# A change to a kernel

A Trainium2 kernel in raw Bass. Each change is traced through the code before it is run; then its result is given, and at the end why.

## The inputs

From the reference program:

~~~python
D_MODEL = 1024
BATCH = 1
SEQ = 512
DEPTH = 1
DEC_BATCH = 8
DEC_SEQ = 1
PAST_LEN = 1024
PAGE_SIZE = 128
D_RNN = D_MODEL
LRU_BLOCKS = 16
LRU_BW = D_RNN // LRU_BLOCKS
CONV_W = 4
LRU_C = 8.0
N_HEADS = 8
HEAD_DIM = 64
N_KV = 2
GROUP = N_HEADS // N_KV
D_Q = N_HEADS * HEAD_DIM
D_KV = N_KV * HEAD_DIM
ROPE_DIM = HEAD_DIM // 4
ROPE_THETA = 500000.0
CMP_LEN = 32
CMP_STRIDE = 16
CMP_HID = 256
SLC_BLOCK = 64
N_SEL = 16
WINDOW = 512
Q_BLOCK = 64
N_EXPERTS = 32
TOP_K = 4
D_FF = D_MODEL
SWIGLU_LIMIT = 7.0
SWIGLU_ALPHA = 1.702
EPS = 1e-6
NEG = -1e30
BIG = 1e30
kernel_name = 'hawk_nsa_moe_step'
~~~

The reference program's inputs, by name, type and shape:

~~~text
x_prompt: float32 [1, 512, 1024]
x_sample: float32 [8, 1, 1024]
page_table: int32 [8, 8]
cache_k_cmp: float32 [1, 80, 128, 2, 64]
cache_v_cmp: float32 [1, 80, 128, 2, 64]
cache_k_slc: float32 [1, 80, 128, 2, 64]
cache_v_slc: float32 [1, 80, 128, 2, 64]
cache_k_win: float32 [1, 8, 512, 2, 64]
cache_v_win: float32 [1, 8, 512, 2, 64]
state_h: float32 [1, 8, 1024]
state_conv: float32 [1, 8, 3, 1024]
g_mix: float32 [1, 1024]
w_in: float32 [1, 1024, 5400]
conv_w: float32 [1, 4, 1024]
conv_b: float32 [1, 1024]
lru_wa: float32 [1, 16, 64, 64]
lru_ba: float32 [1, 16, 64]
lru_wx: float32 [1, 16, 64, 64]
lru_bx: float32 [1, 16, 64]
lru_lambda: float32 [1, 1024]
g_q: float32 [1, 64]
g_k_cmp: float32 [1, 64]
g_k_slc: float32 [1, 64]
g_k_win: float32 [1, 64]
cmp_pos_k: float32 [1, 32, 64]
cmp_w1_k: float32 [1, 32, 64, 256]
cmp_w2_k: float32 [1, 256, 64]
cmp_pos_v: float32 [1, 32, 64]
cmp_w1_v: float32 [1, 32, 64, 256]
cmp_w2_v: float32 [1, 256, 64]
w_proj_a: float32 [1, 1024, 1024]
w_proj_b: float32 [1, 512, 1024]
w_out: float32 [1, 1024, 1024]
g_ffn: float32 [1, 1024]
router_w: float32 [1, 1024, 32]
router_b: float32 [1, 32]
exp_w_up: float32 [1, 32, 1024, 2048]
exp_b_up: float32 [1, 32, 2048]
exp_w_down: float32 [1, 32, 1024, 1024]
exp_b_down: float32 [1, 32, 1024]
~~~

## The kernel

This version passes the check below. Parts that the changes do not touch are left out, as marked.

~~~python
from contextlib import ExitStack
import math
import numpy as np
import concourse.bass as bass
from concourse import mybir
ALU = mybir.AluOpType
ACT = mybir.ActivationFunctionType
AX = mybir.AxisListType.X
F32 = mybir.dt.float32
I32 = mybir.dt.int32
U32 = mybir.dt.uint32
P = 128
D = 1024
KD = D // P
NPR = 512
NSA = 8
NT = NPR + NSA
# ... lines 18 to 22 left out
NPG = PAST // PAGE
NPAGES = NSA * NPG
HD = 64
NKV = 2
NG = 4
# ... lines 28 to 32 left out
TC = QC + KVC + 3 * NH
# ... lines 34 to 38 left out
NE = 32
TOPK = 4
RT = 5
RN = NT // RT
SLOTS = 5 * P
# ... lines 44 to 49 left out
SLOT = 4096
NSLOT = 6
SMALL_IN = 32
ROUTER_IN = 80
VC = 3 * NKV * HD
class Steps:
    def __init__(self, eng, own):
        self.eng, self.own, self.n, self.last = eng, own, {}, None
    def __call__(self, ins, sem=None):
        sem = self.own if sem is None else sem
        self.n[id(sem)] = self.n.get(id(sem), 0) + 1
        ins.then_inc(sem, 1)
        self.last = (sem, self.n[id(sem)])
    def settle(self):
        self.eng.wait_ge(*self.last)
# ... lines 65 to 71 left out
def build(nc, d):
    ctx = ExitStack()
    with ctx:
        def sb(name, shape, dt=F32):
            return ctx.enter_context(nc.sbuf_tensor(name, shape, dt))
        def sem(name):
            return ctx.enter_context(nc.semaphore(name))
        ring = sb("ring", [P, NSLOT * SLOT])
        slab = sb("slab", [P, KD * TC])
# ... lines 81 to 85 left out
        oT_st = sb("oT", [P, NG * NT])
# ... lines 87 to 90 left out
        bank = ctx.enter_context(nc.psum_tensor("bank", [P, 8, 512], F32))
# ... lines 92 to 103 left out
        onesm = part(P)
# ... lines 105 to 114 left out
        pagetab = part(NPAGES)
# ... lines 116 to 120 left out
        eps1 = part(1)
        stat = part(32)
        cbias = part(4)
        ovf = part(2)
# ... lines 125 to 139 left out
        def chunk(name, n=1):
            s = slot_of[name]
            return ring[:, s * SLOT:(s + n) * SLOT]
        def w8(name):
            return chunk(name).rearrange("p (k n) -> p k n", k=KD)
        xsq = ring[:, 4 * SLOT:4 * SLOT + KD * NT].rearrange("p (k t) -> p k t", k=KD)
        rstd = ring[:, 4 * SLOT + KD * NT:4 * SLOT + KD * NT + NT]
        wtok = slab[:, :].rearrange("p (k n) -> p k n", k=KD)
        A = slab[:, 0:4 * NT].rearrange("p (m t) -> p m t", m=4)
        V = slab[:, 4 * NT:8 * NT].rearrange("p (m t) -> p m t", m=4)
        IX = slab[:, 8 * NT:12 * NT].rearrange("p (m t) -> p m t", m=4)
        Y = slab[:, 12 * NT:20 * NT].rearrange("p (m t) -> p m t", m=KD)
        gh = slab[:, 0:4096].rearrange("p (v f h c) -> p v f h c", v=2, f=2, h=2)
        p1c = slab[:, 4096:5120].rearrange("p (b c) -> p b c", b=2)
        hrep = slab[:, 5120:5632].rearrange("p (f h r c) -> p f h r c", f=2, h=2, r=4)
        ghp = slab[:, 5632:6144].rearrange("p (v f c) -> p v f c", v=2, f=2)[:, :, :, 0:64]
        ckT = slab[:, 4096:4608]
        cv = slab[:, 4608:5120].rearrange("p (t c) -> p t c", t=4)
        PR = slab[:, 0:2048].rearrange("p (b h k) -> p b h k", b=2, h=2)
        PT = slab[:, 2048:4096].rearrange("p (b h k) -> p b h k", b=2, h=2)
        OA = slab[:, 5120:5632].rearrange("p (g v e) -> p g v e", g=NG, v=NKV)
        qbd = slab[:, 5632:5696]
        qz = slab[:, 5696:6208]
        sqt = oT_st[:, 0:NHN * HD].rearrange("p (h c) -> p h c", h=NHN)
        gain = oT_st[:, NHN * HD:2 * NHN * HD].rearrange("p (h c) -> p h c", h=NHN)
        bd = oT_st[:, 0:2 * KD * P].rearrange("p (x m c) -> p x m c", x=2, m=KD)
# ... lines 166 to 173 left out
        oS = qf[:, 512:576]
        sw = qf[:, 576:576 + 1024]
        sw2 = slab[:, 0:1024]
        sw2o = slab[:, 1024:1088]
# ... lines 178 to 185 stand in the diff
        xr = kvf[:, 1024:1024 + 2048].rearrange("p (b n) -> p b n", b=2)
        lg = kvf[:, 3072:3072 + RT * NE].rearrange("p (t e) -> p t e", t=RT)
        oh = kvf[:, 3232:3232 + 4 * NE].rearrange("p (k e) -> p k e", k=4)
        gd = kvf[:, 3360:3360 + NE]
        gdT = kvf[:, 3392:3392 + P]
        rj = kvf[:, 3520:3520 + 128]
        gffn = qf[:, 0:D]
        bdn = qf[0:NE, D:2 * D]
        rw = oT_st[:, 0:0]
# ... lines 195 to 197 left out
        rbias, iota_e, slot_e, tri = rcon[:, 0:32], rcon[:, 32:64], rcon[:, 64:96], rcon[:, 96:96 + RN]
        tokid = rcon[:, 200:200 + RT].bitcast(I32)
        m4 = qtf[:, 520:520 + RT * NE].rearrange("p (t e) -> p t e", t=RT)
        mx8 = qtf[:, 680:680 + RT * 8].rearrange("p (t k) -> p t k", t=RT)
        ix8 = qtf[:, 720:720 + RT * 8].rearrange("p (t k) -> p t k", t=RT)
        ixf = qtf[:, 760:760 + RT * 4].rearrange("p (t k) -> p t k", t=RT)
        gate = qtf[:, 780:780 + RT * 4].rearrange("p (t k) -> p t k", t=RT)
        rs = qtf[:, 800:832]
        posn = qtf[:, 832:832 + RT * NE].rearrange("p (t e) -> p t e", t=RT)
        dst = qtf[:, 992:992 + RT * 4].rearrange("p (t k) -> p t k", t=RT)
        dsti = qtf[:, 1012:1012 + RT * 4].rearrange("p (t k) -> p t k", t=RT)
        pairs = qtf[:, 1032:1032 + RT * 8].rearrange("p (t k x) -> p t k x", t=RT, k=4)
        ohall = xn[:, 0:2, :].rearrange("p k t -> p (k t)")[:, 0:RT * 4 * NE]\
            .rearrange("p (t k e) -> p t k e", t=RT, k=4)
        bup = xn[:, 2, 0:512].rearrange("p (e c) -> p e c", e=NE)
        GX = [slab[:, b * D:(b + 1) * D] for b in (0, 1)]
        XT = [slab[:, (2 + b) * D:(3 + b) * D].rearrange("p (k t) -> p k t", k=KD) for b in (0, 1)]
        HT = [slab[:, (4 + b) * D:(5 + b) * D].rearrange("p (k t) -> p k t", k=KD) for b in (0, 1)]
        YR = [slab[:, (6 + b) * D:(7 + b) * D] for b in (0, 1)]
        AA = [slab[:, 8192 + b * 512:8704 + b * 512] for b in (0, 1)]
        UU = [slab[:, 9216 + b * 512:9728 + b * 512] for b in (0, 1)]
        SG = [kvf[:, b * 512:(b + 1) * 512] for b in (0, 1)]
        bu2 = [kvf[:, 1024 + b * 16:1040 + b * 16] for b in (0, 1)]
        trow = nc.dram_tensor("token_rows", (NT + P, D), F32).ap()
        table = nc.dram_tensor("slot_table", (NE * SLOTS, 2), I32).ap()
        S = {n: sem(n) for n in """
            pe_steps act_steps dve_steps pool_steps small_in x_in wtok_in page_in gains_in bd_in
# ... lines 225 to 231 stand in the diff
            ga_done pa_done gb_done pb_done sg_ready m_ready
            wo_done router_in xm_ready ss2 rstd2 t_ready t_turned t_copied lg_done ex_in ex_done gd_ready gd_turned
# ... lines 234 to 240 stand in the diff
        for qt in range(QT_N):
            items.append(("cmp", qt, 0, 0))
            items += [("full", qt, b, g) for b in (1, 2) for g in range(NG)]
            items.append(("out", qt, 0, 0))
# ... lines 245 to 253 left out
        frees = {"ar0": (S["ar_done"], 4), "ag0": (S["ag_done"], 4), "ar1": (S["ar_done"], 8), "ag1": (S["ag_done"], 8),
                 "xsk": (S["cs_done"], 4), "w1k": (S["cp_done"], 2), "xsv": (S["cs_done"], 8), "w1v": (S["cp_done"], 4),
# ... lines 256 to 258 left out
                 "wo0": (S["wo_done"], RT), "wo1": (S["wo_done"], RT)}
        owner = {}
        before = {}
        jj = 0
        for name, n in ring_plan():
            sl = [(jj + i) % NSLOT for i in range(n)]
            before[name] = [owner[x] for x in sl if x in owner]
# ... lines 266 to 271 stand in the diff
            for c in range(4):
                sp.dma_start(wtok[:, 2 * c:2 * c + 2, :], d["w_tok"][:, 2 * c:2 * c + 2, :]).then_inc(S["wtok_in"], 16)
            def slots_free(name):
                for other in dict.fromkeys(before[name]):
                    sp.wait_ge(*frees[other])
# ... lines 277 to 288 stand in the diff
            load("ag1", d["w_ch"][3])
            sp.wait_ge(S["page_in"], 16)
# ... lines 291 to 297 stand in the diff
            slots_free("kwin")
            sp.dma_start(chunk("kwin").rearrange("p (n k) -> p n k", n=NSA), d["k_win"])\
                .then_inc(ring_in[slot_of["kwin"]], 16)
            slots_free("vwin")
            for n in range(NSA):
                sp.dma_start(chunk("vwin")[:, n * WIN:(n + 1) * WIN].rearrange("p (t c) -> p t c", t=4),
# ... lines 304 to 315 left out
            def expert_chunk(e, c):
                dst = ring[:, eslot[c] * SLOT:(eslot[c] + 1) * SLOT]
                if c < 4:
                    q = order[c]
                    src = d["w_up"][bass.ds(e * D, D), q * 512:(q + 1) * 512].rearrange("(k p) n -> p k n", p=P)
                    dst = dst.rearrange("p (k n) -> p k n", k=KD)
                else:
                    src = d["w_down"][bass.ds(e * D + (c - 4) * 512, 512), :].rearrange("(f p) n -> p f n", p=P)
                    dst = dst.rearrange("p (f n) -> p f n", f=4)
                sp.dma_start(dst, src).then_inc(ring_in[eslot[c]], 16)
            for c in range(6):
                sp.wait_ge(*frees[owner[eslot[c]]])
                expert_chunk(0, c)
            with sp.Fori(1, NE) as e:
                for c in range(6):
                    sp.wait_ge(S["ring_used"], 6 * e + c - 5)
                    expert_chunk(e, c)
            sp.wait_ge(S["ovf_ready"], 1)
            most = sp.value_load(ovf[0:1, 1:2].bitcast(I32), min_val=0, max_val=NT)
            with sp.If(most > P):
                with sp.Fori(0, NE) as e:
                    for b in range(4):
                        for c in range(6):
                            sp.wait_ge(S["ring_used"], 24 * e + 6 * (NE + b) + c - 5)
                            expert_chunk(e, c)
        @block.tensor
        def _(pe):
            mm = pe.matmul
            def two_halves(pair, lhsT, rhs, first, last):
# ... lines 345 to 352 left out
            for t in range(TT):
# ... lines 354 to 356 left out
                for k in range(KD):
# ... lines 358 to 360 left out
                    for c, (a, b) in enumerate(((0, 512), (512, 1024), (1024, TC))):
                        r = mm(bank[0:m, 3 * (t % 2) + c, 0:b - a], xn[:, k, t * P:t * P + m], wtok[:, k, a:b],
# ... lines 363 to 397 left out
                if m >= 1:
                    block_gates(m - 1)
            block_gates(KD - 1)
# ... lines 401 to 407 stand in the diff
                    for h in range(2):
                        u = 4 * v + 2 * f + h
                        q = u % 3
                        if u >= 3:
                            pe.wait_ge(S["gh_raw"], u - 2)
                        for x in range(2):
                            for l in range(LP):
                                r = mm(bank[:, 2 * q + x, :], w1[:, x, l, f * P:(f + 1) * P], xs[:, :, 2 * l + h, :],
                                       start=l == 0, stop=l == LP - 1)
                        r.then_inc(S["cs_done"], 1)
            def hidden_prompt(v):
                w1 = chunk(("w1k", "w1v")[v]).rearrange("p (x l f) -> p x l f", x=2, l=LP)
                pe.wait_ge(S["xp_ready"], v + 1)
                for f in range(2):
                    if v or f:
                        pe.wait_ge(S["ghp_raw"], 2 * v + f)
                    for x in range(2):
                        for l in range(LP):
                            r = mm(bank[:, 6, 66 * x:66 * x + 66], w1[:, x, l, f * P:(f + 1) * P], xp[:, v, l, :],
# ... lines 427 to 438 left out
            pe.wait_ge(S["w2_in"], 16)
# ... lines 440 to 442 left out
            for x in range(4):
                f, h = divmod(x, 2)
                a, b = pads[h]
                mm(bank[:, 0, :], w2[:, 0, f, a:b], gh[:, 0, f, h, :], start=x == 0, stop=x == 3)
            for x in range(4):
                f, h = divmod(x, 2)
                a, b = pads[h]
                r = mm(bank[:, 1, 0:32], w2[:, 0, f, a:b], ghp[:, 0, f, h * 32:(h + 1) * 32], start=x == 0, stop=x == 3)
# ... lines 451 to 555 left out
            mm(bank[R, 3, 0:64], rmat[R, :], sw[R, 512:576], start=True, stop=True).then_inc(S["smp_pe"], 1)
# ... lines 557 to 561 left out
            pe.wait_ge(S["kslc_in"], 16 * NPAGES)
            for h in range(2):
                for n in range(NSA):
                    r = mm(bank[R, 5 + h, :], qz[:, n * NROW:(n + 1) * NROW], kslc[:, n * PAST + h * 512:n * PAST + (h + 1) * 512],
# ... lines 566 to 568 left out
            kwin = chunk("kwin")
            for n in range(NSA):
                r = mm(bank[R, 7, :], qz[:, n * NROW:(n + 1) * NROW], kwin[:, n * WIN:(n + 1) * WIN],
                       start=n == 0, stop=n == NSA - 1)
            r.then_inc(S["smp_pe"], 1)
            vslc = chunk("vslc", 2).rearrange("p (g c) -> p g c", g=NPAGES)
            vwin = chunk("vwin").rearrange("p (g c) -> p g c", g=NSA * 4)
            for b, (tiles, vals, dve_at) in enumerate(((NPG, vslc, 4), (4, vwin, 6))):
# ... lines 577 to 583 left out
                if b == 0:
                    pe.wait_ge(S["vslc_in"], 16 * NPAGES)
                else:
                    pe.wait_ge(S["vwin_in"], 16 * NSA)
                for n in range(NSA):
                    for t in range(tiles):
                        r = mm(bank[R, 3 + n // 4, (n % 4) * P:(n % 4 + 1) * P], PT[:, 0, 0:2, :].rearrange("p a k -> p (a k)")[:, t * NROW:(t + 1) * NROW],
# ... lines 591 to 595 left out
            for m in range(KD):
                c = slice((m % 4) * P, (m % 4 + 1) * P)
                for x, (name, done, ks) in enumerate((("ga", "ga_done", KD), ("pa", "pa_done", KD),
# ... lines 599 to 606 left out
                            pe.wait_ge(S["m_ready"], m)
                    w = chunk(name)[:, 0:ks * 512].rearrange("p (k n) -> p k n", k=ks)
                    src = {"pa": Y, "pb": oT}.get(name[:2], xn)
                    for k in range(ks):
# ... lines 611 to 661 stand in the diff
                for k in range(KD):
                    r = pe.transpose(bank[:, 6 + k // 4, (k % 4) * P:(k % 4 + 1) * P], GX[par][:, k * P:(k + 1) * P], ident[:, :])
                r.then_inc(S["x_turned"], 1)
            def block_of(n, par, following):
                for c in range(4):
# ... lines 667 to 671 left out
                    for f in range(4):
                        for k in range(KD):
                            r = mm(bank[:, c, f * P:(f + 1) * P], w[:, k, f * P:(f + 1) * P], XT[par][:, k, :],
                                   start=k == 0, stop=k == KD - 1)
                    r.then_inc(S["ring_used"], 1)
                for c in (4, 5):
# ... lines 678 to 682 left out
                        turn_rows(n + 1, 1 - par)
                    w = ring[:, eslot[c] * SLOT:(eslot[c] + 1) * SLOT].rearrange("p (f n) -> p f n", f=4)
                    for f in range(4):
                        for h in range(2):
# ... lines 687 to 694 stand in the diff
            block_of(NE - 2, 0, True)
            block_of(NE - 1, 1, False)
            pe.wait_ge(S["ovf_ready"], 1)
            most = pe.value_load(ovf[0:1, 1:2].bitcast(I32), min_val=0, max_val=NT)
            with pe.If(most > P):
                with pe.Fori(0, NE) as e:
# ... lines 701 to 704 left out
        def _(act):
            fn = act.activation
            mine = Steps(act, S["act_steps"])
            act.wait_ge(S["small_in"], SMALL_IN)
            act.wait_ge(S["lam_ready"], 1)
            fn(lt[:, 1, :], lt[:, 0, :], ACT.Exp, scale=-1.0).then_inc(S["lam_exp"], 1)
            act.wait_ge(S["x_in"], 16)
            for k in range(KD):
                fn(xsq[:, k, :], xn[:, k, :], ACT.Square).then_inc(S["x_squared"], 1)
            act.wait_ge(S["x_summed"], 1)
            fn(split(rstd), halves(3), ACT.Sqrt, scale=1.0 / D, bias=eps1[:, 0:1]).then_inc(S["x_root"], 1)
            for t in range(TT):
# ... lines 717 to 719 left out
                fn(qraw[0:m, t, :], bank[0:m, b, :], ACT.Copy)
                fn(kvraw[0:m, t, 0:512], bank[0:m, b + 1, :], ACT.Copy)
                fn(kvraw[0:m, t, 512:792], bank[0:m, b + 2, 0:280], ACT.Copy).then_inc(S["tok_copied"], 1)
                act.wait_ge(S["ss_ready"], t + 1)
                fn(rsq[0:m, t, :], ssq[0:m, t, :], ACT.Sqrt, scale=1.0 / HD, bias=eps1[0:m, 0:1]).then_inc(S["rs_root"], 1)
            act.wait_ge(S["qk_turned"], 1)
            for g in range(NG):
                fn(qT[:, g, 0:NPR], bank[:, g, :], ACT.Copy)
            fn(qT[:, :, NPR:NT], bank[:, 7, 0:NG * NSA].rearrange("p (g n) -> p g n", g=NG), ACT.Copy)\
                .then_inc(S["qk_act"], 1)
            def gates_of(m):
# ... lines 731 to 734 left out
                fn(split(A[:, j, :]), halves(2), ACT.Tanh, scale=0.5, bias=hb[:, 0, m:m + 1]).then_inc(S["th_ready"], 1)
                act.wait_ge(S["i_done"], m + 1)
                fn(split(IX[:, j, :]), halves(3), ACT.Tanh, scale=0.5, bias=hb[:, 1, m:m + 1]).then_inc(S["ti_ready"], 1)
            def decays(g):
# ... lines 739 to 747 left out
                for j in range(4):
                    act.wait_ge(S["gap_ready"], 4 * g + j + 1)
                    fn(V[:, j, :], V[:, j, :], ACT.Sqrt, scale=0.25).then_inc(S["gap_root"], 1)
            act.wait_ge(S["lam_ready"], 2)
            for m in range(KD):
# ... lines 753 to 759 left out
                fn(xps[:, m, :, 3], bank[:, 1, NPR - HN:HN], ACT.Copy).then_inc(S["ar_copied"], 1)
                act.wait_ge(S["ag_done"], m + 1)
                fn(split(Y[:, m, :]), halves(1), ACT.Gelu_apprx_tanh).then_inc(S["ag_gelu"], 1)
# ... lines 763 to 768 left out
            def part_copies(v):
                for u in range(4 * v, 4 * v + 4):
# ... lines 771 to 775 left out
                    fn(p1c[:, u % 2, :], bank[:, 2 * (u % 3) + 1, :], ACT.Copy).then_inc(S["p1_copied"], 1)
            def prompt_parts(v):
                for f in range(2):
# ... lines 779 to 782 left out
                    fn(p1c[:, 0, 0:66], bank[:, 6, 66:132], ACT.Copy).then_inc(S["pp_copied"], 1)
            def gelus(v):
                act.wait_ge(S["ghp_raw"], 2 * v + 2)
                for f in range(2):
                    bias = cbias[:, 2 * v + f:2 * v + f + 1]
                    fn(ghp[:, v, f, :], ghp[:, v, f, :], ACT.Gelu_apprx_tanh, bias=bias)
                    x = gh[:, v, f, :, :]
                    fn(x, x, ACT.Gelu_apprx_tanh, bias=bias).then_inc(S["gh_gelu"], 1)
# ... lines 791 to 800 left out
            def exponentials(i):
# ... lines 802 to 806 left out
                if kind == "cmp":
                    act.wait_ge(S["att_ce"], n_cmp[i])
                    fn(PR[:, i % 2, 0, 0:256], PR[:, i % 2, 0, 0:256], ACT.Exp, scale=SCALE).then_inc(S["att_cs"], 1)
# ... lines 810 to 812 left out
                for kv in range(NKV):
                    r = fn(PR[:, i % 2, kv, 0:n], bank[:, 2 * (i % 2) + kv, 0:n], ACT.Exp, scale=SCALE,
                           bias=stat[:, 4 * (i % 2) + kv:4 * (i % 2) + kv + 1],
                           accum_out=stat[:, 4 * (i % 2) + 2 + kv:4 * (i % 2) + 3 + kv])
                r.then_inc(S["att_p"], 1)
            def turned(i):
                kind, qt, b, g = items[i]
                act.wait_ge(S["att_pa"], i + 1)
                if kind == "out":
                    fn(oT[:, :, qt * P:(qt + 1) * P], bank[:, 4, :].rearrange("p (g t) -> p g t", g=NG), ACT.Copy)\
# ... lines 823 to 827 left out
                fn(PT[:, i % 2, 0, 0:n], bank[:, 4, 0:n], ACT.Copy).then_inc(S["att_ta"], 1)
# ... lines 829 to 834 left out
            R = slice(0, NROW)
            act.wait_ge(S["smp_max"], 1)
            fn(sw[R, 0:512], sw[R, 0:512], ACT.Exp, scale=SCALE, bias=stat[R, 8:9], accum_out=stat[R, 9:10])\
                .then_inc(S["smp_act"], 1)
            for b in (1, 2):
                act.wait_ge(S["smp_max"], 1 + b)
                fn(stat[R, 12:13], stat[R, 11:12], ACT.Exp, scale=SCALE, bias=stat[R, 8:9])
# ... lines 842 to 846 left out
                fn(out, src, ACT.Exp, scale=SCALE, bias=stat[R, 8:9], accum_out=stat[R, 9:10]).then_inc(S["smp_act"], 1)
            for m in range(KD):
                for x, done in ((0, "ga_done"), (1, "gb_done")):
                    act.wait_ge(S[done], m + 1)
# ... lines 851 to 873 stand in the diff
                act.wait_ge(S["x_turned"], n + 1)
                fn(XT[par][:, :, :], bank[:, 6:8, :].rearrange("p b (k t) -> p (b k) t", k=4), ACT.Copy)\
                    .then_inc(S["xt_ready"], 1)
            def block_of(n, par, following):
                for hf in range(2):
                    act.wait_ge(S["up_read"], 4 * n + 2 * hf + 5)
                    fn(SG[hf], AA[hf], ACT.Sigmoid, scale=ALPHA).then_inc(S["sig_ready"], 1)
# ... lines 881 to 883 left out
                fn(YR[par].rearrange("p (b n) -> p b n", b=2), bank[:, 4:6, :], ACT.Copy, scale=entf[par][:, 1:2])\
                    .then_inc(S["y_scaled"], 1)
            turned_rows(0, 0)
            with act.Fori(0, NE // 2 - 1) as pair:
# ... lines 888 to 891 left out
            act.wait_ge(S["ovf_ready"], 1)
            most = act.value_load(ovf[0:1, 1:2].bitcast(I32), min_val=0, max_val=NT)
            with act.If(most > P):
                with act.Fori(0, NE) as e:
# ... lines 896 to 899 left out
        def _(dve):
            v = nc.vector
            mine = Steps(dve, S["dve_steps"])
            def one(ins, sem=None):
                mine(ins, sem)
                mine.settle()
            one(v.memset(eps1[:, :], EPS))
# ... lines 907 to 1190 left out
            def branch_max(b):
                if b == 0:
                    dve.wait_ge(S["smp_pe"], 4)
                    one(v.tensor_tensor(sw[R, :].rearrange("p (h j k) -> p h j k", h=2, j=8),
                                        bank[R, 5:7, :].rearrange("p h (j k) -> p h j k", j=8),
                                        four.rearrange("p (h j o) -> p h j o", h=2, o=1).to_broadcast([NROW, 2, 8, 64]), ALU.add))
                    one(v.tensor_reduce(stat[R, 10:11], sw[R, :], AX, ALU.max))
                else:
                    dve.wait_ge(S["smp_pe"], 5)
                    one(v.tensor_reduce(stat[R, 10:11], bank[R, 7, 1:WIN], AX, ALU.max))
# ... lines 1201 to 1206 left out
            def branch_out(b, tiles):
# ... lines 1208 to 1216 left out
                one(v.tensor_tensor(x.rearrange("p (b a) e -> p b a e", b=2), bank[R, 3:5, :].rearrange("p b (a e) -> p b a e", e=HD),
                                    sel16[R, :].rearrange("p (b a o) -> p b a o", b=2, o=1).to_broadcast([NROW, 2, 8, HD]), ALU.mult))
                one(v.tensor_reduce(sw2o[R, :], sw2[R, :].rearrange("p (a e) -> p e a", e=HD), AX, ALU.add))
# ... lines 1220 to 1233 left out
            for m in range(KD):
                dve.wait_ge(S["sg_ready"], 2 * m + 1)
                dve.wait_ge(S["pa_done"], m + 1)
                one(v.scalar_tensor_tensor(split(mT[:, m, :]), split(sg[:, 0, :]), 1.0, halves(1), ALU.add, ALU.mult))
                dve.wait_ge(S["sg_ready"], 2 * m + 2)
                dve.wait_ge(S["pb_done"], m + 1)
# ... lines 1240 to 1270 stand in the diff
                one(v.tensor_scalar(gate[N, t, :], ixf[N, t, :], stat[N, 5:6], None, ALU.mult))
                if t >= 1:
                    dve.wait_ge(S["gd_turned"], t)
                one(v.tensor_scalar(gd[N, :], ohall[N, t, 0, :], gate[N, t, 0:1], None, ALU.mult))
# ... lines 1275 to 1295 stand in the diff
                one_bias = bu2[par]
                v.tensor_copy(one_bias, bup[:, bass.ds(e, 1), :].rearrange("p o c -> p (o c)")).then_inc(S["bias_ready"], 1)
                dve.wait_ge(S["bias_ready"], n + 1)
                for hf in range(2):
# ... lines 1300 to 1319 left out
            with dve.Fori(0, NE // 2) as pair:
                block_of(2 * pair, 2 * pair, 0)
                block_of(2 * pair + 1, 2 * pair + 1, 1)
            dve.wait_ge(S["ovf_ready"], 1)
            most = dve.value_load(ovf[0:1, 1:2].bitcast(I32), min_val=0, max_val=NT)
            with dve.If(most > P):
                with dve.Fori(0, NE) as e:
# ... lines 1327 to 1329 left out
        def _(pool):
            dma = pool.dma_start
            dma(small[:, 0:d["small"].shape[1]], d["small"]).then_inc(S["small_in"], 16)
            dma(ident[:, :], d["ident"]).then_inc(S["small_in"], 16)
            dma(pagetab[0:1, :].bitcast(I32), d["pages"]).then_inc(S["page_in"], 16)
            dma(gain.rearrange("p h c -> p (h c)"), d["gains"]).then_inc(S["gains_in"], 16)
            dma(table, d["table0"]).then_inc(S["table_in"], 16)
            dma(trow[NT:NT + P, :], d["zeros"]).then_inc(S["table_in"], 16)
            dma(d["y"][NT:NT + P, :], d["zeros"]).then_inc(S["table_in"], 16)
            dma(d["o_kwin"][:, :, 0:WIN - 1], d["k_win"][:, :, 1:WIN]).then_inc(S["outs_done"], 16)
            dma(d["o_vwin"][:, 0:WIN - 1, :], d["v_win"][:, 1:WIN, :]).then_inc(S["outs_done"], 16)
            pool.wait_ge(S["qk_ready"], TT)
            dma(oT_st[:, 0:2 * KD * P], d["blockw"]).then_inc(S["bd_in"], 16)
            for t in range(TT):
                m = fraction(t)
                dma(d["o_kv"][t * P:t * P + m, :], kvraw[0:m, t, 0:KVC]).then_inc(S["kv_out"], 16)
# ... lines 1346 to 1351 stand in the diff
            dma(d["o_h"], hout).then_inc(S["outs_done"], 16)
            dma(d["o_pconv"], pconv).then_inc(S["outs_done"], 16)
            dma(d["o_sconv"], xps).then_inc(S["outs_done"], 16)
            pool.wait_ge(S["ck_copied"], 1)
            dma(smask[0:NROW, :], d["smask"]).then_inc(S["smask_in"], 16)
            pool.wait_ge(S["smp_dve"], 9)
            dma(gffn[:, :], d["g_ffn"]).then_inc(S["router_in"], 16)
            dma(bdn[:, :], d["b_down"]).then_inc(S["router_in"], 16)
# ... lines 1360 to 1389 stand in the diff
                pool.sem_inc(S["pool_steps"], 1)
                pool.indirect_dma_start(out=GX[par][:, :], out_offset=None, in_=trow[:, :],
                                        in_offset=bass.IndirectOffsetOnAxis(ap=ent[par][:, 0:1].bitcast(U32), axis=0))\
                    .then_inc(S["xg_in"], 16)
            def add_rows(n, par):
                pool.wait_ge(S["y_scaled"], n + 2)
                pool.sem_inc(S["pool_steps"], 1)
                pool.indirect_dma_start(out=d["y"][:, :], out_offset=bass.IndirectOffsetOnAxis(ap=ent[par][:, 0:1].bitcast(U32), axis=0),
# ... lines 1398 to 1403 stand in the diff
                    add_rows(2 * pair + b, b)
                    gather(2 * pair + (b + 2), b, (2 * pair + (b + 2)) * SLOTS)
            add_rows(NE - 2, 0)
            add_rows(NE - 1, 1)
            pool.wait_ge(S["ovf_ready"], 1)
            most = pool.value_load(ovf[0:1, 1:2].bitcast(I32), min_val=0, max_val=NT)
            with pool.If(most > P):
                with pool.Fori(0, NE) as e:
# ... lines 1412 to 1415 left out
def _constants():
# ... lines 1417 to 1447 left out
    c["rcon"] = np.concatenate([np.tile(np.arange(NE, dtype=f), (P, 1)), np.tile(np.arange(NE, dtype=f) * SLOTS, (P, 1)),
                                (np.arange(P)[:, None] < np.arange(RN)[None, :]).astype(f)], 1)
    c["tokid"] = (np.arange(RT)[None, :] * RN + np.arange(P)[:, None]).astype(np.int32)
# ... lines 1451 to 1453 left out
def _layouts(x):
# ... lines 1455 to 1457 left out
    rows = np.concatenate([x["x_prompt"][0], x["x_sample"][:, 0]], 0)
# ... lines 1459 to 1471 left out
    tok = np.concatenate([q] + kv[0::2] + kv[1::2] + [ng], 1)
# ... lines 1473 to 1554 left out
~~~

## The check

Each version is built for the chip and then run in the instruction-level simulator with its race detector on. The run must end, and the outputs must be finite and agree with the reference within bounds. A version can fail by a data race, a semaphore race, a deadlock, NaN or inf, wrong values, a read of memory that it has not written, or a refusal by the build. The simulator fills memory that was never written with NaN and refuses most reads of bytes that still belong to an earlier tile.

## Change 1, to the kernel above

~~~diff
--- before.py
+++ after.py
@@ -178,8 +178,8 @@
         mT = slab[:, 0:KD * NT].rearrange("p (k t) -> p k t", k=KD)
         sg = slab[:, 4160:4160 + 2 * NT].rearrange("p (b t) -> p b t", b=2)
         mb = slab[:, 5200:5200 + NT]
-        sq_rows = slab[:, 4160:4160 + D]
-        xm = slab[:, 6240:6240 + 2048].rearrange("p (b n) -> p b n", b=2)
+        sq_rows = oT_st[:, 0:D]
+        xm = slab[:, 5120:5120 + 3 * D].rearrange("p (b n) -> p b n", b=3)
         tn = slab[:, 8288:8288 + 2048].rearrange("p (b n) -> p b n", b=2)
         kvf = kvraw[:, :, :].rearrange("p t c -> p (t c)")
         tT = kvf[:, 0:KD * P].rearrange("p (k t) -> p k t", k=KD)
@@ -225,7 +225,7 @@
             x_squared x_summed x_root xn_ready rms_free tok_done tok_copied ss_ready rs_root qk_ready qk_turned qk_dve qk_act
             kv_out ar_done ar_copied ag_done ag_gelu r_done i_done th_ready ti_ready xc_ready decay_ready gap_ready
             gap_root y_ready lam_ready lam_exp gates_t gates_ready
-            xsk_in xsv_in kslc_in vslc_in w2_in
+            xsk_in xsv_in xsv_in_pool kslc_in vslc_in w2_in
             cs_done p1_copied gh_raw xp_ready vt_done cp_done pp_copied ghp_raw gh_gelu hrep_ready ck_done ck_copied
             att_s att_max att_p att_pc att_ce att_cs att_ta att_td att_pa att_pv att_o rec_free vwin_in
             smp_pe smp_dve smp_act smp_max smask_in bias_ready u_ready ua_ready
@@ -234,7 +234,8 @@
             gd_copied bd_done y0_ready m4_ready pos_done ent_ready table_in scattered bup_in ovf_ready
             xg_in ent_in x_turned xt_ready ring_used up_read sig_ready h_ready y_scaled y_added
             outs_done cache_out""".split()}
-        x_rows_in, t_out, y0_out = ([sem(f"{n}{b}") for b in (0, 1)] for n in ("x_rows_in", "t_out", "y0_out"))
+        x_rows_in, t_out = ([sem(f"{n}{b}") for b in (0, 1)] for n in ("x_rows_in", "t_out"))
+        y0_out = [sem(f"y0_out{b}") for b in range(3)]
         ring_in = [sem(f"ring_in{i}") for i in range(NSLOT)]
         block = ctx.enter_context(nc.Block())
         items = []
@@ -266,6 +267,12 @@
             for x in sl:
                 owner[x] = name
             jj += n
+        def some_pages(eng, dst, pool, signal, first, n):
+            with eng.Fori(first // 4, (first + n) // 4) as i:
+                rows = [eng.value_load(pagetab[0:1, bass.ds(4 * i + u, 1)].bitcast(I32), min_val=0, max_val=d["n_phys"] - 1)
+                        for u in range(4)]
+                for u, page in enumerate(rows):
+                    eng.dma_start(dst[:, bass.ds((4 * i + u) * P, P)], pool[bass.ds(page * P, P), :]).then_inc(signal, 16)
         @block.sync
         def _(sp):
             sp.dma_start(xn[:, :, :], d["xT"]).then_inc(S["x_in"], 16)
@@ -277,12 +284,9 @@
             def load(name, src):
                 slots_free(name)
                 sp.dma_start(chunk(name)[:, 0:src.shape[1]], src).then_inc(ring_in[slot_of[name]], 16)
-            def load_pages(name, pool, signal):
+            def load_pages(name, pool, signal, pages=NPAGES):
                 slots_free(name)
-                dst = chunk(name, 2)
-                with sp.Fori(0, NPAGES) as i:
-                    page = sp.value_load(pagetab[0:1, bass.ds(i, 1)].bitcast(I32), min_val=0, max_val=d["n_phys"] - 1)
-                    sp.dma_start(dst[:, bass.ds(i * P, P)], pool[bass.ds(page * P, P), :]).then_inc(signal, 16)
+                some_pages(sp, chunk(name, 2), pool, signal, 0, pages)
             load("ar0", d["w_ch"][0])
             load("ag0", d["w_ch"][2])
             load("ar1", d["w_ch"][1])
@@ -291,7 +295,7 @@
             sp.wait_ge(S["rms_free"], 1)
             load_pages("xsk", d["k_cmp"], S["xsk_in"])
             load("w1k", d["w1"][0])
-            load_pages("xsv", d["v_cmp"], S["xsv_in"])
+            load_pages("xsv", d["v_cmp"], S["xsv_in"], NPAGES // 2)
             load("w1v", d["w1"][1])
             load_pages("kslc", d["k_slc"], S["kslc_in"])
             load_pages("vslc", d["v_slc"], S["vslc_in"])
@@ -401,7 +405,11 @@
             def hidden_samples(v):
                 xs = chunk(("xsk", "xsv")[v], 2).rearrange("p (g l c) -> p g l c", g=NPAGES, l=2 * LP)
                 w1 = chunk(("w1k", "w1v")[v]).rearrange("p (x l f) -> p x l f", x=2, l=LP)
-                pe.wait_ge(S[("xsk_in", "xsv_in")[v]], 16 * NPAGES)
+                if v == 0:
+                    pe.wait_ge(S["xsk_in"], 16 * NPAGES)
+                else:
+                    pe.wait_ge(S["xsv_in"], 8 * NPAGES)
+                    pe.wait_ge(S["xsv_in_pool"], 8 * NPAGES)
                 name = ("w1k", "w1v")[v]
                 pe.wait_ge(ring_in[slot_of[name]], count_of[name])
                 for f in range(2):
@@ -611,51 +619,66 @@
                         r = two_halves(x, w[:, k, c], src[:, k, :], k == 0, k == ks - 1)
                     r.then_inc(S[done], 1)
             def out_rows(t):
-                tok = slice(t * RN, (t + 1) * RN)
+                if t >= 2:
+                    pe.wait_ge(S["xm_ready"], t - 1)
                 for h in range(2):
                     w = w8(f"wo{h}")
                     if t == 0:
                         pe.wait_ge(ring_in[slot_of[f"wo{h}"]], count_of[f"wo{h}"])
                     for k in range(KD):
-                        r = mm(bank[0:RN, h, :], mT[:, k, tok], w[:, k, :], start=k == 0, stop=k == KD - 1)
+                        r = mm(bank[0:RN, 6 * (t % 2) + h, :], mT[:, k, t * RN:(t + 1) * RN], w[:, k, :],
+                               start=k == 0, stop=k == KD - 1)
                 r.then_inc(S["wo_done"], 1)
+            def places(t):
+                pe.wait_ge(S["m4_ready"], t + 1)
+                if t == RT - 1:
+                    pe.wait_ge(S["ent_ready"], t)
+                for u in range(t + 1):
+                    lhs = tri if u == t else onesm[:, 0:RN]
+                    r = mm(bank[0:RN, 5, P:P + NE], lhs[0:RN, :], m4[0:RN, u, :], start=u == 0, stop=u == t)
+                if t == RT - 1:
+                    for u in range(RT):
+                        r = mm(bank[0:RN, 5, P + NE:P + 2 * NE], onesm[0:RN, 0:RN], m4[0:RN, u, :],
+                               start=u == 0, stop=u == RT - 1)
+                r.then_inc(S["pos_done"], 1)
             def route_rows(t):
                 pe.wait_ge(S["t_ready"], t + 1)
-                if t >= 1:
-                    pe.wait_ge(S["t_copied"], t)
+                if t >= 2:
+                    pe.wait_ge(S["y0_ready"], t - 1)
                 for k in range(KD):
                     r = pe.transpose(bank[:, 2 + k // 4, (k % 4) * P:(k % 4) * P + RN], tn[0:RN, t % 2, k * P:(k + 1) * P],
                                      ident[0:RN, 0:RN])
                 r.then_inc(S["t_turned"], 1)
                 pe.wait_ge(S["t_copied"], t + 1)
+                if t >= 1:
+                    pe.wait_ge(S["m4_ready"], t)
                 for k in range(KD):
                     r = mm(bank[0:RN, 4, t * NE:(t + 1) * NE], tT[:, k, 0:RN], rwt[:, k, :], start=k == 0, stop=k == KD - 1)
                 r.then_inc(S["lg_done"], 1)
             def down_biases(t):
                 pe.wait_ge(S["gd_ready"], t + 1)
+                pe.wait_ge(S["ent_ready"], t + 1)
+                if t == RT - 1:
+                    pe.wait_ge(S["ovf_ready"], 1)
                 pe.transpose(bank[0:NE, 5, 0:RN], gd[0:RN, :], ident[0:RN, 0:RN]).then_inc(S["gd_turned"], 1)
                 pe.wait_ge(S["gd_copied"], t + 1)
-                if t >= 1:
+                if t == RT - 1:
                     pe.wait_ge(S["y0_ready"], t)
                 for h in range(2):
-                    r = mm(bank[0:RN, 6 + h, :], gdT[0:NE, 0:RN], bdn[:, h * 512:(h + 1) * 512], start=True, stop=True)
+                    r = mm(bank[0:RN, 2 + h, :], gdT[0:NE, 0:RN], bdn[:, h * 512:(h + 1) * 512], start=True, stop=True)
                 r.then_inc(S["bd_done"], 1)
             pe.wait_ge(S["m_ready"], KD)
-            pe.wait_ge(S["router_in"], ROUTER_IN)
-            for t in range(RT):
-                if t >= 1:
-                    pe.wait_ge(S["xm_ready"], t)
-                out_rows(t)
-                route_rows(t)
-                down_biases(t)
-            pe.wait_ge(S["m4_ready"], RT)
-            for t in range(RT):
-                for u in range(t + 1):
-                    lhs = tri if u == t else onesm[:, 0:RN]
-                    mm(bank[0:RN, 0, t * NE:(t + 1) * NE], lhs[0:RN, :], m4[0:RN, u, :], start=u == 0, stop=u == t)
-            for u in range(RT):
-                r = mm(bank[0:RN, 0, RT * NE:(RT + 1) * NE], onesm[0:RN, 0:RN], m4[0:RN, u, :], start=u == 0, stop=u == RT - 1)
-            r.then_inc(S["pos_done"], 1)
+            for t in range(RT + 2):
+                if t < RT:
+                    out_rows(t)
+                if t == 1:
+                    pe.wait_ge(S["router_in"], ROUTER_IN)
+                if t >= 2:
+                    places(t - 2)
+                if 1 <= t <= RT:
+                    route_rows(t - 1)
+                if t >= 2:
+                    down_biases(t - 2)
             def turn_rows(n, par):
                 pe.wait_ge(S["xg_in"], 16 * n + 16)
                 pe.wait_ge(S["xt_ready"], n + 1)
@@ -687,8 +710,9 @@
                             r = mm(bank[:, 4 + h, :], HT[par][:, 4 * (c - 4) + f, :], w[:, f, h * 512:(h + 1) * 512],
                                    start=c == 4 and f == 0, stop=c == 5 and f == 3)
                     r.then_inc(S["ring_used"], 1)
-            pe.wait_ge(S["scattered"], 16 * RT * TOPK)
+            pe.wait_ge(S["xm_ready"], RT)
             turn_rows(0, 0)
+            pe.wait_ge(S["y0_ready"], RT)
             with pe.Fori(0, NE // 2 - 1) as pair:
                 block_of(2 * pair, 0, True)
                 block_of(2 * pair + 1, 1, True)
@@ -851,23 +875,27 @@
                     if m >= 1:
                         act.wait_ge(S["m_ready"], m)
                     fn(split(sg[:, x, :]), halves(2 * x), ACT.Tanh, scale=0.5).then_inc(S["sg_ready"], 1)
-            for t in range(RT):
-                act.wait_ge(S["xm_ready"], t + 1)
-                fn(sq_rows[0:RN, :], xm[0:RN, t % 2, :], ACT.Square, accum_out=stat[0:RN, 0:1]).then_inc(S["ss2"], 1)
-                act.wait_ge(S["ss2"], t + 1)
-                fn(stat[0:RN, 1:2], stat[0:RN, 0:1], ACT.Sqrt, scale=1.0 / D, bias=eps1[0:RN, 0:1]).then_inc(S["rstd2"], 1)
-                act.wait_ge(S["t_turned"], t + 1)
-                if t >= 1:
-                    act.wait_ge(S["lg_done"], t)
-                fn(tT[:, :, 0:RN], bank[:, 2:4, :].rearrange("p b (k t) -> p (b k) t", k=4)[:, :, 0:RN], ACT.Copy)\
-                    .then_inc(S["t_copied"], 1)
-                act.wait_ge(S["ex_in"], t + 1)
-                fn(ixf[0:RN, t, :], ixf[0:RN, t, :], ACT.Exp, bias=stat[0:RN, 2:3], accum_out=stat[0:RN, 3:4])\
-                    .then_inc(S["ex_done"], 1)
-                act.wait_ge(S["gd_turned"], t + 1)
-                if t >= 1:
-                    act.wait_ge(S["bd_done"], t)
-                fn(gdT[0:NE, 0:RN], bank[0:NE, 5, 0:RN], ACT.Copy).then_inc(S["gd_copied"], 1)
+            for t in range(RT + 2):
+                if 1 <= t <= RT:
+                    act.wait_ge(S["t_turned"], t)
+                    if t >= 2:
+                        act.wait_ge(S["lg_done"], t - 1)
+                    fn(tT[:, :, 0:RN], bank[:, 2:4, :].rearrange("p b (k t) -> p (b k) t", k=4)[:, :, 0:RN], ACT.Copy)\
+                        .then_inc(S["t_copied"], 1)
+                if t < RT:
+                    act.wait_ge(S["xm_ready"], t + 1)
+                    fn(sq_rows[0:RN, :], xm[0:RN, t % 3, :], ACT.Square, accum_out=stat[0:RN, 0:1]).then_inc(S["ss2"], 1)
+                    act.wait_ge(S["ss2"], t + 1)
+                    fn(stat[0:RN, 1:2], stat[0:RN, 0:1], ACT.Sqrt, scale=1.0 / D, bias=eps1[0:RN, 0:1]).then_inc(S["rstd2"], 1)
+                if t >= 2:
+                    act.wait_ge(S["gd_turned"], t - 1)
+                    if t >= 3:
+                        act.wait_ge(S["bd_done"], t - 2)
+                    fn(gdT[0:NE, 0:RN], bank[0:NE, 5, 0:RN], ACT.Copy).then_inc(S["gd_copied"], 1)
+                if 1 <= t <= RT:
+                    act.wait_ge(S["ex_in"], t)
+                    x = ixf[0:RN, t - 1, :]
+                    fn(x, x, ACT.Exp, bias=stat[0:RN, 2:3], accum_out=stat[0:RN, 3:4]).then_inc(S["ex_done"], 1)
             act.sem_inc(S["xt_ready"], 1)
             act.sem_inc(S["y_scaled"], 1)
             def turned_rows(n, par):
@@ -1240,31 +1268,35 @@
                 one(v.scalar_tensor_tensor(split(mb), split(sg[:, 1, :]), 1.0, halves(3), ALU.add, ALU.mult))
                 one(v.tensor_tensor(mT[:, m, :], mT[:, m, :], mb, ALU.add), S["m_ready"])
             N = slice(0, RN)
-            for t in range(RT):
-                b = t % 2
+            def residual(t):
                 dve.wait_ge(S["wo_done"], t + 1)
-                dve.wait_ge(x_rows_in[b], 16 * (t // 2 + 1))
-                if t >= 2:
-                    dve.wait_ge(y0_out[b], 16 * (t // 2))
-                x = xm[N, b, :].rearrange("p (h n) -> p h n", h=2)
-                one(v.scalar_tensor_tensor(x, bank[N, 0:2, :], 0.5, xr[N, b, :].rearrange("p (h n) -> p h n", h=2),
-                                           ALU.mult, ALU.add), S["xm_ready"])
+                dve.wait_ge(x_rows_in[t % 2], 16 * (t // 2 + 1))
+                if t >= 3:
+                    dve.wait_ge(y0_out[t % 3], 16)
+                b = 6 * (t % 2)
+                one(v.scalar_tensor_tensor(xm[N, t % 3, :].rearrange("p (h n) -> p h n", h=2), bank[N, b:b + 2, :], 0.5,
+                                           xr[N, t % 2, :].rearrange("p (h n) -> p h n", h=2), ALU.mult, ALU.add), S["xm_ready"])
+            def normalise(t):
                 dve.wait_ge(S["rstd2"], t + 1)
                 one(v.reciprocal(stat[N, 4:5], stat[N, 1:2]))
                 if t >= 2:
-                    dve.wait_ge(t_out[b], 16 * (t // 2))
+                    dve.wait_ge(t_out[t % 2], 16 * (t // 2))
                     dve.wait_ge(S["t_turned"], t - 1)
-                dve.wait_ge(S["router_in"], ROUTER_IN)
-                one(v.scalar_tensor_tensor(tn[N, b, :], xm[N, b, :], stat[N, 4:5], gffn[N, :], ALU.mult, ALU.mult), S["t_ready"])
+                if t == 0:
+                    dve.wait_ge(S["router_in"], ROUTER_IN)
+                one(v.scalar_tensor_tensor(tn[N, t % 2, :], xm[N, t % 3, :], stat[N, 4:5], gffn[N, :], ALU.mult, ALU.mult),
+                    S["t_ready"])
+            def choose(t):
                 dve.wait_ge(S["lg_done"], t + 1)
                 one(v.tensor_tensor(lg[N, t, :], bank[N, 4, t * NE:(t + 1) * NE], rbias[N, :], ALU.add))
                 one(v.max(mx8[N, t, :], lg[N, t, :]))
+                mine(v.tensor_scalar(stat[N, 2:3], mx8[N, t, 0:1], -1.0, None, ALU.mult))
+                one(v.tensor_copy(ixf[N, t, :], mx8[N, t, 0:4]), S["ex_in"])
                 one(v.max_index(ix8[N, t, :].bitcast(U32), mx8[N, t, :], lg[N, t, :]))
-                one(v.tensor_scalar(stat[N, 2:3], mx8[N, t, 0:1], -1.0, None, ALU.mult))
-                one(v.tensor_copy(ixf[N, t, :], mx8[N, t, 0:4]), S["ex_in"])
                 one(v.tensor_copy(rs[N, 0:4], ix8[N, t, 0:4].bitcast(U32)))
                 for k in range(TOPK):
-                    one(v.tensor_scalar(ohall[N, t, k, :], iota_e[N, :], rs[N, k:k + 1], None, ALU.is_equal))
+                    mine(v.tensor_scalar(ohall[N, t, k, :], iota_e[N, :], rs[N, k:k + 1], None, ALU.is_equal))
+                mine.settle()
                 one(v.tensor_reduce(m4[N, t, :], ohall[N, t, :, :].rearrange("p k e -> p e k"), AX, ALU.add), S["m4_ready"])
                 dve.wait_ge(S["ex_done"], t + 1)
                 one(v.reciprocal(stat[N, 5:6], stat[N, 3:4]))
@@ -1275,21 +1307,33 @@
                 for k in range(1, TOPK):
                     one(v.scalar_tensor_tensor(gd[N, :], ohall[N, t, k, :], gate[N, t, k:k + 1], gd[N, :], ALU.mult, ALU.add),
                         S["gd_ready"] if k == TOPK - 1 else None)
-                dve.wait_ge(S["bd_done"], t + 1)
-                one(v.tensor_tensor(x, x, bank[N, 6:8, :], ALU.add), S["y0_ready"])
-            dve.wait_ge(S["pos_done"], 1)
-            one(v.tensor_copy(posn[N, :, :], bank[N, 0, 0:RT * NE].rearrange("p (t e) -> p t e", t=RT)))
-            for t in range(RT):
-                one(v.tensor_tensor(posn[N, t, :], posn[N, t, :], slot_e[N, :], ALU.add))
+            def places(t):
+                dve.wait_ge(S["pos_done"], t + 1)
+                one(v.tensor_tensor(posn[N, t, :], bank[N, 5, P:P + NE], slot_e[N, :], ALU.add))
                 x = ohall[N, t, :, :]
                 one(v.tensor_tensor(x, x, posn[N, t, :].rearrange("p (o e) -> p o e", o=1).to_broadcast([RN, 4, NE]), ALU.mult))
+                mine(v.tensor_copy(pairs[N, t, :, 0].bitcast(I32), tokid[N, t:t + 1].to_broadcast([RN, 4])))
+                mine(v.tensor_copy(pairs[N, t, :, 1], gate[N, t, :]))
                 one(v.tensor_reduce(dst[N, t, :], x, AX, ALU.add))
-                one(v.tensor_copy(dsti[N, t, :].bitcast(I32), dst[N, t, :]))
-                one(v.tensor_copy(pairs[N, t, :, 0].bitcast(I32), tokid[N, t:t + 1].to_broadcast([RN, 4])))
-                one(v.tensor_copy(pairs[N, t, :, 1], gate[N, t, :]))
-            one(v.tensor_reduce(ovf[N, 0:1], bank[N, 0, RT * NE:(RT + 1) * NE], AX, ALU.max))
-            one(v.tensor_copy(ovf[N, 1:2].bitcast(I32), ovf[N, 0:1]), S["ovf_ready"])
-            one(v.tensor_copy(rs[N, 8:9], rs[N, 0:1]), S["ent_ready"])
+                one(v.tensor_copy(dsti[N, t, :].bitcast(I32), dst[N, t, :]), S["ent_ready"])
+            def first_rows(t):
+                dve.wait_ge(S["bd_done"], t + 1)
+                x = xm[N, t % 3, :].rearrange("p (h n) -> p h n", h=2)
+                one(v.tensor_tensor(x, x, bank[N, 2:4, :], ALU.add), S["y0_ready"])
+            for t in range(RT + 2):
+                if t < RT:
+                    residual(t)
+                if t >= 2:
+                    places(t - 2)
+                if t == RT + 1:
+                    one(v.tensor_reduce(ovf[N, 0:1], bank[N, 5, P + NE:P + 2 * NE], AX, ALU.max))
+                    one(v.tensor_copy(ovf[N, 1:2].bitcast(I32), ovf[N, 0:1]), S["ovf_ready"])
+                if t < RT:
+                    normalise(t)
+                if 1 <= t <= RT:
+                    choose(t - 1)
+                if t >= 2:
+                    first_rows(t - 2)
             dve.wait_ge(S["bup_in"], 16)
             dve.sem_inc(S["up_read"], 4)
             def block_of(n, e, par):
@@ -1346,6 +1390,9 @@
             dma(d["o_vwin"][:, WIN - 1, :], kvraw[0:NSA, QT_N, VC + 2 * P:VC + 3 * P]).then_inc(S["kv_out"], 16)
             pool.wait_ge(S["qk_dve"], 1)
             dma(d["o_kwin"][:, :, WIN - 1], kT[:, 2, NPR:NT], allow_slow_non_contiguous=True).then_inc(S["outs_done"], 16)
+            for other in dict.fromkeys(before["xsv"]):
+                pool.wait_ge(*frees[other])
+            some_pages(pool, chunk("xsv", 2), d["v_cmp"], S["xsv_in_pool"], NPAGES // 2, NPAGES // 2)
             pool.wait_ge(S["rec_free"], 1)
             pool.wait_ge(S["i_done"], KD)
             dma(w2.rearrange("p v f c -> p (v f c)"), d["w2"]).then_inc(S["w2_in"], 16)
@@ -1360,30 +1407,32 @@
             dma(rwt.rearrange("p k e -> p (k e)"), d["router_w"]).then_inc(S["router_in"], 16)
             dma(rcon[:, 0:200], d["rcon"]).then_inc(S["router_in"], 16)
             dma(tokid, d["tokid"]).then_inc(S["router_in"], 16)
+            def first_rows_out(t):
+                pool.wait_ge(S["y0_ready"], t + 1)
+                dma(d["y"][t * RN:(t + 1) * RN, :], xm[0:RN, t % 3, :]).then_inc(y0_out[t % 3], 16)
             pool.wait_ge(S["kv_out"], 16 * (TT + 1))
-            for t in range(RT + 1):
-                if t < RT:
-                    if t >= 2:
-                        pool.wait_ge(S["xm_ready"], t - 1)
-                    dma(xr[0:RN, t % 2, :], d["x_rows"][t * RN:(t + 1) * RN, :]).then_inc(x_rows_in[t % 2], 16)
-                if t >= 1:
-                    pool.wait_ge(S["t_ready"], t)
-                    dma(trow[(t - 1) * RN:t * RN, :], tn[0:RN, (t - 1) % 2, :]).then_inc(t_out[(t - 1) % 2], 16)
-                    pool.wait_ge(S["y0_ready"], t)
-                    dma(d["y"][(t - 1) * RN:t * RN, :], xm[0:RN, (t - 1) % 2, :]).then_inc(y0_out[(t - 1) % 2], 16)
+            for t in range(2):
+                dma(xr[0:RN, t, :], d["x_rows"][t * RN:(t + 1) * RN, :]).then_inc(x_rows_in[t], 16)
             pool.wait_ge(S["m_ready"], KD)
             dma(bup.rearrange("p e c -> p (e c)"), d["b_up"]).then_inc(S["bup_in"], 16)
-            pool.wait_ge(S["ent_ready"], 1)
             pool.wait_ge(S["table_in"], 48)
-            for t in range(RT):
-                for k in range(TOPK):
-                    pool.indirect_dma_start(out=table, out_offset=bass.IndirectOffsetOnAxis(ap=dsti[0:RN, t, k:k + 1].bitcast(U32), axis=0),
-                                            in_=pairs[0:RN, t, k, :].bitcast(I32), in_offset=None)\
-                        .then_inc(S["scattered"], 16)
+            for t in range(RT + 2):
+                if t < RT:
+                    pool.wait_ge(S["t_ready"], t + 1)
+                    dma(trow[t * RN:(t + 1) * RN, :], tn[0:RN, t % 2, :]).then_inc(t_out[t % 2], 16)
+                if t + 2 < RT:
+                    dma(xr[0:RN, t % 2, :], d["x_rows"][(t + 2) * RN:(t + 3) * RN, :]).then_inc(x_rows_in[t % 2], 16)
+                if t >= 2:
+                    pool.wait_ge(S["ent_ready"], t - 1)
+                    for k in range(TOPK):
+                        pool.indirect_dma_start(out=table, out_offset=bass.IndirectOffsetOnAxis(ap=dsti[0:RN, t - 2, k:k + 1].bitcast(U32), axis=0),
+                                                in_=pairs[0:RN, t - 2, k, :].bitcast(I32), in_offset=None)\
+                            .then_inc(S["scattered"], 16)
+                    if t < RT + 1:
+                        first_rows_out(t - 2)
             pool.wait_ge(S["scattered"], 16 * RT * TOPK)
             for b in (0, 1):
                 pool.wait_ge(t_out[b], 16 * ((RT + 1 - b) // 2))
-                pool.wait_ge(y0_out[b], 16 * ((RT + 1 - b) // 2))
             def gather(n, par, row):
                 dma(ent[par][:, :], table[bass.ds(row, P), :]).then_inc(S["ent_in"], 16)
                 pool.wait_ge(S["ent_in"], 16 * n + 16)
@@ -1398,6 +1447,9 @@
                                         in_=YR[par], in_offset=None, compute_op=ALU.add).then_inc(S["y_added"], 16)
                 pool.wait_ge(S["y_added"], 16 * n + 16)
             gather(0, 0, 0)
+            first_rows_out(RT - 1)
+            for b in range(3):
+                pool.wait_ge(y0_out[b], 16 * ((RT + 2 - b) // 3))
             gather(1, 1, SLOTS)
             with pool.Fori(0, NE // 2 - 1) as pair:
                 for b in range(2):
~~~

### Trace

1. The diff, hunk by hunk.
   - Views: `sq_rows` moves to `oT_st[:, 0:1024]`. `xm` becomes three slots in slab 5120:8192.
   - Semaphores: `xsv_in_pool` is added, and `y0_out` becomes three.
   - `some_pages` is new: four register loads from `pagetab` and four DMAs per trip.
   - SP: `load_pages` uses it, and xsv loads only half its pages there.
   - PE `hidden_samples`: waits on two semaphores for xsv.
   - PE router: `out_rows` alternates banks 0-1 and 6-7, `places` uses bank 5, `down_biases` uses banks 2-3, in a skewed loop.
   - PE before experts: `scattered` wait replaced by `xm_ready`, then `y0_ready`.
   - ACT and DVE: the same skew; some settles become unsettled `mine`.
   - Pool: the second half of xsv, per-tile scatters, and the last `y` rows sent after `gather(0)`.

2. Slab bytes. `mT` is 0:4160, `sg` 4160:5200, `mb` 5200:5720, `tn` 8288:10336. Does `xm` (5120:8192) hit live `sg`, `mb` or `Y`? `residual(0)` waits `wo_done`, and PE issues `out_rows` after `m_ready` reaches KD, so their last readers have finished. `sq_rows` overlays `oT`, whose pb matmuls precede the same `m_ready`. Closed.

3. Banks 0-1 and 6-7. `out_rows(2)` waits `xm_ready` 1 and `out_rows(3)` waits 2, so each pair has been read by `residual(t-2)`. `turn_rows(0, 0)` reuses 6-7 after `xm_ready` 5. Closed.

4. Banks 2-3. `route_rows(t)` waits `y0_ready` t-1, so `first_rows(t-2)` has read them. `down_biases(s)` follows `route_rows(s+1)`, which passed `t_copied` s+2 and `y0_ready` s. For s=4 no route precedes it, and the explicit `y0_ready` 4 covers that. Expert blocks wait `y0_ready` 5. Closed.

5. Banks 4 and 5. The logits matmul for t waits `m4_ready` t, after DVE read bank 4. In bank 5, `places` uses columns 128:192 and the transpose 0:104. Can PE write while DVE or ACT reads? `down_biases(t)` waits `ent_ready` t+1, and for t=4 also `ovf_ready`; the next `places` follows `gd_copied`. The Trainium skill's PSUM page says the bank must be guarded, not the address; these waits do that. The two groups at t=4 run one after the other, so clearing written-bits does not damage a sum.

6. Deadlock, trip t=2. PE: `out_rows(2)`, `places(0)`, `route_rows(1)`, `down_biases(0)`. DVE: `residual(2)`, `places(0)`, `normalise(2)`, `choose(1)`, `first_rows(0)`. ACT: copy 1, square 2, gdT copy 0, exp 1. `normalise(2)` needs `rstd2` 3, which needs `t_turned` 2, which needs `t_ready` 2 from DVE's trip 1. `choose(1)` needs `ex_done` 2; ACT first needs `gd_turned` 1, which PE gives after `ent_ready` 1 and `gd_ready` 1, both earlier. No cycle. At t=6, `ovf_ready` precedes `down_biases(4)`'s need of it, and `first_rows(3)` was in trip 5. No cycle.

7. DMA buffers. `residual(3)` waits `y0_out[0]` ≥ 16; Pool sends row block 0 in trip 2 after `y0_ready` 1. `residual(4)` uses `y0_out[1]`. Final counts are 2, 2, 1, equal to (7, 6, 5)//3. The `xr` reload for t+2 follows `t_ready` t+1, so `residual(t)` is finished. `t_out` totals 3 and 2 agree.

8. Unsettled writes. `stat[N, 2:3]` is issued before the `ixf` copy that raises `ex_in`, and ACT reads it as bias. Does a later increment cover it? The Trainium skill calls VectorE's queue strict FIFO, and the passing ACT code publishes three copies with one `tok_copied`; taken as covered. The `ohall` writes meet `mine.settle()`, and the `pairs` writes are covered by the settle after the reduce on the same semaphore.

9. The late `y` block. Block 4 sits in `xm` slot 1, 6144:7168, which is `YR[0]`. Can ACT write `YR[0]` of expert 0 while that DMA reads? In `block_of(0, 0, True)` PE runs `turn_rows(1, 1)` before the last down matmuls, and it waits `xg_in` 32. Pool issues `gather(1, 1, SLOTS)` only after the `y0_out` waits. ACT's copy needs those matmuls. Closed. `HT[1]` (slot 0) is later still, and `add_rows(0)` comes after those waits too.

10. Page loads. NPAGES is 64, so SP runs trips 0 to 7, pages 0-31, and Pool trips 8 to 15, pages 32-63. PE waits 512 on each semaphore, 32 × 16. From the printed load order, xsv takes slots 1 and 2, whose owners are ag0 and ar1; Pool waits `frees` of both, `ag_done` 4 and `ar_done` 8.

11. Who writes `pagetab` before Pool's `value_load`? `dma(pagetab[0:1, :].bitcast(I32), d["pages"]).then_inc(S["page_in"], 16)` on Pool's queue. SP has `sp.wait_ge(S["page_in"], 16)` after `load("ag1", ...)`. Does Pool wait for it? Its waits up to the new code are `qk_ready`, `qk_dve`, `ag_done` 4 and `ar_done` 8; none is `page_in`. Does one carry it through SP? ar0, ag0, ar1 and ag1 are all issued before SP's wait, so `ar_done` and `ag_done` do not depend on it. The `qk` semaphores come from token work, whose printed inputs include x, `wtok` and gains.

12. Does the later gains DMA on the same queue close it? The Trainium skill's DMA page makes the completion semaphore the ordering an author has and refuses queue placement as a substitute. It also says the increment lands after earlier writes from that SDMA engine, so the table has in practice arrived by then. Yet no wait on the table's own semaphore stands between its DMA write and Pool's register read. Left-out DVE lines could wait `page_in`, but nothing printed shows it.

13. Forecast. Banks, slots, counts and the late `y` block all close. What remains is Pool reading `pagetab` with no wait on `page_in`. Values should be right by timing, so the expected first failure is the race detector's report of that DMA write against the Pool read. The doubt is whether the detector accepts queue order through gains.

Verdict before the run: it fails with a data race (chance of passing: 39 in 100).

### Result

The version passed the check.

## Why change 1 passed

A near version failed with a data race:

~~~text
PsumBankConflict: PSUM bank conflict (core 0): PE WRITE(bank) and the earlier DVE READ(bank) both use PSUM bank 5, partitions 0-31, and nothing orders them: the earlier instruction is DVE instruction #914 and engine PE is only synchronized with DVE instructions through #913.
Prior Instruction I-7507 : DVE TensorReduce wait:S[ent_ready]>=5 out=[dt.float32@small_set+1467:[[1670, 104], [1, 1]]] in=[dt.float32@bank_set+2720:[[4096, 104], [1, 32]]] op=AluOpType.max axis=AxisListType.X  update:S[dve_steps]++1
[cut]
~~~

From that version to this one:

~~~diff
--- before.py
+++ after.py
@@ -659,4 +659,6 @@
                 pe.wait_ge(S["gd_ready"], t + 1)
                 pe.wait_ge(S["ent_ready"], t + 1)
+                if t == RT - 1:
+                    pe.wait_ge(S["ovf_ready"], 1)
                 pe.transpose(bank[0:NE, 5, 0:RN], gd[0:RN, :], ident[0:RN, 0:RN]).then_inc(S["gd_turned"], 1)
                 pe.wait_ge(S["gd_copied"], t + 1)
~~~

The tightest place is bank 5 at the last row tile. `places(RT - 1)` leaves expert totals in columns 160:192. DVE signals `ent_ready` 5 from the `dsti` copy, and only afterwards reads the totals with `v.tensor_reduce(ovf[N, 0:1], bank[N, 5, P + NE:P + 2 * NE], AX, ALU.max)`. PE's next write to that bank is the transpose into `bank[0:NE, 5, 0:RN]`. The passing version adds `pe.wait_ge(S["ovf_ready"], 1)`; that increment belongs to the copy issued after the reduce has settled.

The near version lacks this wait. Its message names the reduce as #914 (32 inputs, 104 partitions) and PE synchronised only through #913, likely the copy that raises `ent_ready`. The PE write is not quoted in the part shown; it is likely the transpose, PE's next write to that bank.

The columns are disjoint, yet the rule goes by bank and 32-partition quadrant. The message applies it, and the Trainium skill's PSUM page states it: overlapping accesses there raise an error and can return wrong data. The other bank-5 reads are ordered by `ent_ready` t+1 and `gd_copied` t+1.

The trace in hindsight. Steps 12 and 13 went wrong; what step 11 found is true, and step 5 had already closed the near version's fault. Step 11 found no `page_in` wait on Pool, and step 13 took that as a race. Step 12 quoted the fact against this and then discounted it: the gains DMA follows `dma(pagetab[0:1, :].bitcast(I32), d["pages"])` on the same queue, and the Trainium skill's DMA page says a semaphore increment lands after every earlier write from that SDMA engine, with all 16 engines posting on SWDGE. A consumer that waits for `gains_in` before `qk_ready` therefore carries the page table to Pool. That this chain is what satisfied the detector is likely, not shown by the run. The page's warning about queues concerns a DMA that reads what another wrote, not a read behind a full later count.

Step 8 leans partly on other passing code. The bias write to `stat[N, 2:3]` increments `dve_steps`, while ACT waits on `ex_in`; the simulator's pass leaves the chip unsettled there.

To carry over. When a PSUM bank gains a second result read by a later instruction, check that the next PE write to that bank waits on the last reader's signal, even when the columns differ. Before calling a missing DMA wait a race, check whether a later SWDGE completion on the same queue and from the same engines already covers it.
